# A change to a kernel

A Trainium2 kernel in raw Bass. Each change is traced through the code before it is run; then its result is given, and at the end why.

## The inputs

From the reference program:

~~~python
D_MODEL = 1024
BATCH = 1
SEQ = 256
DEPTH = 2
DEC_BATCH = 8
DEC_SEQ = 4
PAST_LEN = 2048
PAGE_SIZE = 128
N_MIXERS = 2
N_A_LAYERS = (DEPTH + 1) // 2
N_B_LAYERS = DEPTH // 2
D_RNN = D_MODEL
N_RG_BLOCKS = 16
RG_BLOCK = D_RNN // N_RG_BLOCKS
RG_CONV_W = 4
RG_C = 8.0
D_CONV = D_MODEL
CONF_CONV_W = 31
N_KEYS = 128
N_EXPERTS = N_KEYS * N_KEYS
N_RHEADS = 8
D_KEY = 256
D_HALF = D_KEY // 2
TOPK = 16
EXPERT_BLOCK = 128
EPS = 1e-6
kernel_name = 'hawk_conformer_peer_hybrid_step'
~~~

The reference program's inputs, by name, type and shape:

~~~text
x_prompt: float32 [1, 256, 1024]
x_sample: float32 [8, 4, 1024]
state_rglru_h: float32 [1, 8, 1024]
state_rglru_conv: float32 [1, 8, 3, 1024]
state_conformer_conv: float32 [1, 8, 30, 1024]
norm_mix: float32 [2, 1024]
norm_ffn: float32 [2, 1024]
norm_final: float32 [1024]
rg_w_in: float32 [1, 1024, 2048]
rg_conv_w: float32 [1, 4, 1024]
rg_conv_b: float32 [1, 1024]
rg_w_a: float32 [1, 16, 64, 64]
rg_b_a: float32 [1, 1024]
rg_w_i: float32 [1, 16, 64, 64]
rg_b_i: float32 [1, 1024]
rg_lambda: float32 [1, 1024]
rg_w_out: float32 [1, 1024, 1024]
cf_w_pw1: float32 [1, 1024, 2048]
cf_b_pw1: float32 [1, 2048]
cf_dw_w: float32 [1, 31, 1024]
cf_dw_b: float32 [1, 1024]
cf_ln_g: float32 [1, 1024]
cf_ln_b: float32 [1, 1024]
cf_w_pw2: float32 [1, 1024, 1024]
cf_b_pw2: float32 [1, 1024]
peer_w_q: float32 [2, 1024, 2048]
peer_sub_keys: float32 [2, 8, 2, 128, 128]
peer_u: float32 [2, 16384, 1024]
peer_v: float32 [2, 16384, 1024]
~~~

## The kernel

This version passes the check below. Parts that the changes do not touch are left out, as marked.

~~~python
from contextlib import ExitStack
import concourse.bass as bass
from concourse import mybir
ALU = mybir.AluOpType
ACT = mybir.ActivationFunctionType
AX_X = mybir.AxisListType.X
F32 = mybir.dt.float32
F32R = mybir.dt.float32r
BF16 = mybir.dt.bfloat16
U32 = mybir.dt.uint32
P = 128
D = 1024
CH = D // P
TP = 256
NSEQ, SL = 8, 4
TS = NSEQ * SL
T = TP + TS
RG_W, CF_W = 4, 31
SIDE_TAPS = 14
HEADS, KEYS, TOPK = 8, 128, 16
GROUPS = 2 * HEADS
PICKS = HEADS * TOPK
EPS = 1e-6
RG_C = 8.0
LOWEST = -3.0e38
DEPTH = 2
SLOTS = 4
LANDS = 2
LEAD = 3
HELD = 90
HS = 38
BLOCKS = ((0, HS), (HS, HELD), (HELD, HELD + HS))
IN0, IN_N = 0, 16
OUT0, OUT_N = 16, 8
Q0, Q_N = 24, 16
UA0 = 40
STREAM_V = ((104, 1), (136, 3), (232, 1), (264, 1))
HT = 64
def stream_u(e):
    k = e - HT
    return UA0 + e if k < 0 else 136 + 3 * (k // 2) + 1 + k % 2
def stream_v(e, half):
    start, stride = STREAM_V[2 * (e // HT) + half]
    return start + stride * (e % HT // 2)
def layer_slabs():
    slabs = [("IN", r, r - IN0) for r in range(IN_N)]
    slabs += [("OUT", r, r - OUT0) for r in range(OUT0, OUT0 + OUT_N)]
    slabs += [("Q", r, r - Q0) for r in range(Q0, Q0 + Q_N)]
    slabs += [("U", stream_u(e), e) for e in range(HELD)]
# ... lines 50 to 58 left out
LAYER = layer_slabs()
SLABS = len(LAYER)
TOTAL = DEPTH * SLABS
PASSES = 4
PASS_HALF = (1, 0, 1, 0)
PASS_ENDS = [max(r for r, s in enumerate(LAYER) if s[0] == "V" and s[3] == p) for p in range(PASSES)]
PASS_STARTS = [min(r for r, s in enumerate(LAYER) if s[0] == "V" and s[3] == p) for p in range(PASSES)]
V_AT = [r for r, s in enumerate(LAYER) if s[0] == "V"]
V_INDEX = {r: i for i, r in enumerate(V_AT)}
U_INDEX = {r: i for i, r in enumerate(r for r, s in enumerate(LAYER) if s[0] == "U")}
PAIRS = len(V_INDEX)
RAW = 6
POOL_END = 46
BY_POOL = [n % SLABS < POOL_END and not LEAD <= n % SLABS < Q0 + RAW + LEAD for n in range(TOTAL)]
GTOK = (12, 8, 12)
GCH = [T // t for t in GTOK]
GATE0 = [sum(GCH[:b]) for b in range(len(BLOCKS))]
GATES = sum(GCH)
ROUTED = 76
def gate_schedule():
    at = []
    for b in range(len(BLOCKS)):
        kind = [(s[0], s[2] // HELD * 2 + (s[2] % HELD >= HS)) if s[0] in "UV" else None for s in LAYER]
        made = max(r for r, k in enumerate(kind) if k == ("U", b))
        first = ROUTED if b == 0 else made + 1
        last = min(r for r, k in enumerate(kind) if k == ("V", b)) - 4
        if b == 1:
            first = min(r for r, k in enumerate(kind) if k == ("V", 0))
        room = [1.5 if LAYER[r][0] == "V" else 2.3 for r in range(first, last + 1)]
        total, done, r = sum(room), 0.0, first - 1
        for c in range(GCH[b]):
            while done <= total * c / GCH[b] and r < last:
                r += 1
                done += room[r - first]
            at.append(r)
    return at
ONEHOTS_AT = gate_schedule()
LATE = (4, 5, 6, 7, 0, 1, 2, 3)
USE_IN, USE_Q, USE_U, USES = 0, 8, 8 + (Q_N - RAW) // 2, 8 + (Q_N - RAW) // 2 + 64
X_OUT, X_ALL = 8, 8 + 4 * PASSES
SUM_MIX, SUM_FFN, SUM_PIVOT, SUM_MEAN, SUM_VAR, SUM_FINAL = (0, 2), (1, 6), 3, 4, 5, 7
SQ_ACT = {0: 4, 1: 12, 2: 16, 5: 24, 6: 32, 7: 36}
SQ_DVE = {0: 4, 2: 5, 7: 6}
SRC_LRU, SRC_FFN, SRC_FINAL = 0, (CH, 2 * CH), 3 * CH
PIVOT = 4
PUB_MIX, PUB_OUT, PUB_RAW, PUB_FFN = (0, 4), (1, 5), (2, 6), (3, 7)
READS = 2 * (CH - 1)
CF_STORES = 1 + CH
TERMS = 3
SCORED = 9
ADDED = 5
TURN_AT = (72, 74)
EXP_AT = (54, 67, 73)
PICKS_AT = (73, 75)
COLS, _n = {}, 0
for _name, _w in (("norm_mix", 16), ("norm_ffn", 16), ("norm_final", 8), ("rg_conv_w", 32),
                  ("rg_conv_b", 8), ("rg_b_a", 8), ("rg_b_i", 8), ("rg_lambda", 8),
                  ("cf_b_pw1", 16), ("cf_dw_w", CF_W * 8), ("cf_dw_b", 8), ("cf_ln_g", 8),
                  ("cf_ln_b", 8), ("cf_b_pw2", 8), ("state_h", 64), ("state_conv", 192)):
    COLS[_name] = _n
    _n += _w
NCOL = _n
EXT = TP + RG_W - 1 + NSEQ * (SL + RG_W - 1)
EXT_S = TP + RG_W - 1
ZEXT = TP + CF_W - 1 + NSEQ * (SL + CF_W - 1)
ZEXT_S = TP + CF_W - 1
ZROW = SL + CF_W - 1
def build(nc, x0, stream, cols_d, keys_d, blocks_d, cstate_d, y_d, h_d, rgc_d, cfp_d, cfs_d):
    with ExitStack() as ctx:
        def sb(name, shape, dt=F32):
            return ctx.enter_context(nc.sbuf_tensor(name, shape, dt))
        def sem(name):
            return ctx.enter_context(nc.semaphore(name))
# ... lines 132 to 151 left out
        def view(base, lo, *dims):
            n = 1
            for d in dims:
                n *= d
            v = base[:, lo:lo + n]
            names = "abcd"[:len(dims)]
            if len(dims) > 1:
                v = v.rearrange(f"p ({' '.join(names)}) -> p {' '.join(names)}",
                                **dict(zip(names, dims)))
            return v
        CT = CH * T
# ... lines 163 to 169 left out
        z_ext = view(flat, 0, CH, ZEXT)
# ... lines 171 to 179 left out
        Q_SLOT, TOP_SLOT, SCORE_SLOT = 16, 44, 48
        q_t = view(flat, Q_SLOT * T, GROUPS, T)
        TOPS = (2 * GROUPS + 4) * TOPK
# ... lines 183 to 186 left out
        CAND_SLOT, SQ_SLOT = 64, 82
# ... lines 188 to 190 left out
        B, C, E = 0, 2048, 4096
# ... lines 192 to 211 left out
        def onehot_views(b, buf):
            base, tok, n = 2 * (C, B)[buf], GTOK[b], BLOCKS[b][1] - BLOCKS[b][0]
            j = view(work_b, base, tok // 2, KEYS, 2)
            mask = view(work_b, base + tok * KEYS, tok // 2, n, 2)
            terms = [view(work_b, base + tok * (KEYS + (k + 1) * n), tok // 2, n, 2) for k in range(TERMS)]
            assert tok * (KEYS + (TERMS + 1) * n) <= 4096
            return j, mask, terms
        ps = ctx.enter_context(nc.psum_tensor("ps", [P, 8, 512], F32))
        LIN, NORM, GBANK, ACC = 0, 2, 2, 4
        SMP_BANK = 7
        def score_bank(u):
            return 2 + u % 5
        def out_bank(n):
            return (LIN, LIN + 1, ACC)[n % 3]
        def pair_bank(n):
            return (LIN, LIN + 1, 6, 7)[n % 4]
        def gate_bank(j):
            return (2, 3, 5, 6, 7)[j % 5]
# ... lines 230 to 233 left out
        slab_used = sem("slab_used")
        evacuated = [sem("evacuated_0"), sem("evacuated_1")]
# ... lines 236 to 240 left out
        x_updated = sem("x_updated")
# ... lines 242 to 249 left out
        act_hi_ready = sem("act_hi_ready")
        act_lo_ready = sem("act_lo_ready")
        act_read = sem("act_read")
# ... lines 253 to 277 left out
        glu_ready = sem("glu_ready")
# ... lines 279 to 288 left out
        stored = sem("stored")
# ... lines 290 to 292 left out
        def pairs(v):
            return v.rearrange("p a (n two) -> p a n two", two=2)
        def per_token(v, shape):
            return v.rearrange("p (a two) -> p a two", two=2).unsqueeze(2).to_broadcast(shape)
        def of_token(v, t):
            return v[:, t // 2, :, t % 2]
        def col(name, c, n=1):
            return cols[:, COLS[name] + c:COLS[name] + c + n]
        def lo_ready(n):
            made = BY_POOL[:n + 1].count(BY_POOL[n])
            return (lo_by_pool if BY_POOL[n] else lo_by_dve), made
        def slots_of(r):
            e = LAYER[r][2] % HELD
            return slice(e, e + (1 if LAYER[r][0] == "U" else 2))
        def block_of(r):
            e = LAYER[r][2]
            return 2 * (e // HELD) + (e % HELD >= HS)
        @block.sync
        def _(sp):
            for n in range(TOTAL):
                if n >= LANDS:
                    ready, count = lo_ready(n - LANDS)
                    sp.wait_ge(ready, count)
                place = n // SLABS * SLABS + LAYER[n % SLABS][1]
                sp.dma_start(land[:, n % LANDS, :], stream[place]).then_inc(landed[n % LANDS], 16)
                if n == 0:
                    sp.dma_start(cols[:, :], cols_d).then_inc(loaded, 16)
                if n == 1:
                    for half in range(2):
                        h4 = slice(4 * half, 4 * half + 4)
                        sp.dma_start(x[:, h4, :], x0[:, h4, :]).then_inc(x_in[half], 16)
                if n == LANDS:
                    sp.wait_ge(consts_ready, 3)
                    for m in range(2):
                        for b in range(2):
                            sp.dma_start(blocks[64 * b:64 * b + 64, m, :, 64 * b:64 * b + 64],
                                         blocks_d[m, b]).then_inc(loaded_l, 16)
                    sp.dma_start(keys, keys_d[0]).then_inc(loaded_l, 16)
            for c in range(CH):
                sp.wait_ge(src_ready, SRC_FINAL + c + 1)
                sp.dma_start(y_d[:, c, :], sq[:, c, :]).then_inc(stored, 16)
            sp.wait_ge(stored, 16 * (CH + CF_STORES))
            sp.wait_ge(states_out, 32)
        @block.gpsimd
        def _(pool):
# ... lines 338 to 346 left out
            def wide_weights():
                pool.wait_ge(slab_used, max(r for r in V_AT if block_of(r) == 1) + 1)
                pool.wait_ge(loaded, 16)
                nc.gpsimd.memset(wide_w, 0.0).then_inc(wide_ready, 1)
                pool.wait_ge(wide_ready, 1)
                taps = cols[:, COLS["cf_dw_w"]:COLS["cf_dw_w"] + CF_W * CH].rearrange("p (k c) -> p c k", c=CH)
                for t in range(SL):
                    nc.gpsimd.tensor_copy(wide_w[:, :, t, t:t + CF_W], taps).then_inc(wide_ready, 1)
            for n in range(TOTAL):
                if BY_POOL[n]:
# ... lines 357 to 363 left out
        def _(act):
            def tap_diagonals(c):
                for k in range(SIDE_TAPS):
                    if c:
                        act.wait_ge(tap_added, SIDE_TAPS * (c - 1) + k + 1)
                    nc.scalar.activation(diag[:, k, :], ident[:, :], ACT.Copy,
                                         scale=col("cf_dw_w", k * CH + c)).then_inc(diag_ready, 1)
            def side_taps(c):
                act.wait_ge(glu_ready, c + 1)
                if c >= 2:
                    act.wait_ge(cv_ready, c - 1)
                for s in range(2):
                    k = SIDE_TAPS + s
                    w, src = col("cf_dw_w", k * CH + c), z_ext[:, c, k:k + TP]
                    if s:
                        ins = nc.scalar.activation(cv_side[:, c % 2, s, :], src, ACT.Copy, scale=w)
                    else:
                        ins = nc.scalar.activation(cv_side[:, c % 2, s, :], src, ACT.Identity, scale=w,
                                                   bias=col("cf_dw_b", c))
                ins.then_inc(side_ready, 1)
            def store_state(n):
                if n == 0:
                    act.wait_ge(evacuated[1], USES + USE_Q)
                    act.dma_start(cfp_d, z_ext[:, :, ZEXT_S - (CF_W - 1):ZEXT_S]).then_inc(stored, 16)
                elif n <= CH:
                    c = n - 1
                    act.dma_start(cfs_d[:, c], z_ext[:, c, ZEXT_S:ZEXT].rearrange(
                        "p (s w) -> p s w", s=NSEQ)[:, :, SL:]).then_inc(stored, 16)
            def split(n):
                if n >= TOTAL:
                    return
                m = n % SLOTS
                act.wait_ge(landed[n % LANDS], 16 * (n // LANDS) + 16)
                if n >= SLOTS:
                    act.wait_ge(slab_used, n - SLOTS + 1)
                nc.scalar.copy(w_hi[:, m, :], land[:, n % LANDS, :]).then_inc(w_hi_ready, 1)
            def square(c, x_count):
                act.wait_ge(x_updated, x_count)
                nc.scalar.activation(sq[:, c, :], x[:, c, :], ACT.Square).then_inc(sq_act, 1)
            def root(n):
                act.wait_ge(summed, n + 1)
                nc.scalar.activation(rstd[:, :], ps[:, NORM, 0:T], ACT.Sqrt, bias=EPS,
                                     scale=1.0 / D).then_inc(std_ready, 1)
            def raw_hi(c, name, c0):
                nc.scalar.activation(act_hi[:, c, :], x[:, c, :], ACT.Copy,
                                     scale=col(name, c0 + c)).then_inc(act_hi_ready, 1)
            def publish(ready, base):
                for c in range(CH):
                    act.wait_ge(ready, base + c + 1)
                    nc.scalar.copy(act_hi[:, c, :], sq[:, c, :]).then_inc(act_hi_ready, 1)
            def layer(L):
                base = L * SLABS
                use = L * USES
                def used(r):
                    act.wait_ge(slab_used, base + r + 1)
                if L:
                    for c in range(4):
                        act.wait_ge(x_updated, X_ALL * L - 3 + c)
                        raw_hi(c, "norm_mix", CH)
                    for c in range(4):
                        square(c, X_ALL * L - 3 + c)
                else:
                    act.wait_ge(loaded, 16)
# ... lines 427 to 439 left out
                if L == 0:
                    for n in range(IN_N):
# ... lines 442 to 444 left out
                        if n < CH:
                            c = n
                            if n == 0:
                                act.wait_ge(prefix_ready, 1)
                            act.wait_ge(evacuated[n % 2], use + USE_IN + n // 2 + 1)
                            w, b = col("rg_conv_w", c), col("rg_conv_b", c)
                            nc.scalar.activation(xc[:, c, 0:TP], ext[:, c, 0:TP], ACT.Identity, bias=b, scale=w)
# ... lines 452 to 477 left out
                    for k in range(2):
                        act.wait_ge(evacuated[k], use + USE_Q)
                    for half in range(2):
                        part = gate[:, 4 * half:4 * half + 4, :]
                        nc.scalar.activation(part, part, ACT.Gelu_apprx_tanh).then_inc(gelu_ready, 1)
                    publish(src_ready, SRC_LRU)
                else:
                    for n in range(IN_N):
                        split(base + IN0 + n + LEAD)
                        if n % 2:
                            tap_diagonals(n // 2)
# ... lines 489 to 493 left out
                        nc.scalar.activation(glu_gate[:, c % 2, :], glu_gate[:, c % 2, :], ACT.Sigmoid,
                                             bias=col("cf_b_pw1", CH + c)).then_inc(evacuated[0], 1)
                        if c == CH - 1:
                            act.wait_ge(summed, SUM_PIVOT + 1)
# ... lines 498 to 505 left out
                    act.wait_ge(summed, SUM_MEAN + 1)
                    nc.scalar.activation(mean, ps[:, ACC, 0:T], ACT.Copy,
                                         scale=1.0 / D).then_inc(std_ready, 1)
                    act.wait_ge(var_ready, 1)
                    nc.scalar.activation(rstd[:, :], var, ACT.Sqrt, bias=EPS).then_inc(std_ready, 1)
                    for c in range(CH):
                        act.wait_ge(scaled, c + 1)
                        nc.scalar.activation(sq[:, c, :], cv[:, c, :], ACT.Silu,
                                             bias=col("cf_ln_b", c),
                                             scale=col("cf_ln_g", c)).then_inc(silu_ready, 1)
                        act.wait_ge(silu_ready, c + 1)
                        nc.scalar.copy(act_hi[:, c, :], sq[:, c, :]).then_inc(act_hi_ready, 1)
                for n in range(OUT_N):
                    split(base + OUT0 + n + LEAD)
                    if n:
                        square(n - 1, X_ALL * L + n)
                for c in range(CH):
                    if c < CH - 1:
                        act.wait_ge(act_read, READS * L + c + 1)
                    else:
                        act.wait_ge(x_updated, X_ALL * L + X_OUT)
                    raw_hi(c, "norm_ffn", L * CH)
                square(CH - 1, X_ALL * L + X_OUT)
                def scores_out(b):
                    for u in (2 * b, 2 * b + 1):
                        act.wait_ge(scored, SCORED * L + u + 1)
                        nc.scalar.copy(scores[u % 2][:, 4 * b:4 * b + 4, :].rearrange("p g k -> p (g k)"),
                                       ps[:, score_bank(u), :]).then_inc(scores_copied, 1)
                    if b == 3:
                        act.wait_ge(scored, SCORED * (L + 1))
                        nc.scalar.copy(scores[2].rearrange("p g k -> p (g k)"),
                                       ps[:, SMP_BANK, :]).then_inc(scores_copied, 1)
                for n in range(Q_N):
                    split(base + Q0 + n + LEAD)
                    if n == 0:
                        root(SUM_FFN[L])
                    if n == RAW - 1:
                        for c in range(CH):
                            act.wait_ge(src_ready, SRC_FFN[L] + c + 1)
                            if c < CH - 1:
                                act.wait_ge(act_read, READS * L + CH - 1 + c + 1)
                            else:
                                used(Q0 + RAW - 1)
                            nc.scalar.copy(act_hi[:, c, :], sq[:, c, :]).then_inc(act_hi_ready, 1)
                    if n % 4 == 1 and n > 1:
                        scores_out(n // 4 - 1)
                    if n >= RAW:
                        used(Q0 + n)
                        nc.scalar.copy(q_t[:, n, :], ps[:, LIN + n % 2, 0:T]).then_inc(evacuated[n % 2], 1)
                    if L == 1:
                        store_state(n)
                    elif n == 0:
                        act.wait_ge(states_ready, 3 + CH)
                        act.dma_start(h_d, h_last[:, :, :]).then_inc(states_out, 16)
                    elif n == 2:
                        act.dma_start(rgc_d, rg_last[:, :, :, :]).then_inc(states_out, 16)
                if L == 1:
                    act.wait_ge(stored, 16 * CF_STORES)
                for r in range(UA0, SLABS):
                    kind = LAYER[r][0]
                    if r + 1 < SLABS and LAYER[r + 1][0] == "V":
                        v, b = V_INDEX[r + 1], block_of(r + 1)
                        ring = 2 * (v % 2)
                        if v >= 2:
                            act.wait_ge(slab_used, base + V_AT[v - 2] + 1)
                        elif L:
                            act.wait_ge(slab_used, base)
                        act.wait_ge(gated, GATES * L + GATE0[b] + GCH[b])
                        nc.scalar.copy(g_hi[:, ring:ring + 2, :],
                                       hidden[:, slots_of(r + 1), :]).then_inc(g_hi_ready, 1)
                    split(base + r + LEAD)
                    if r == SLABS - 5 and L == 0:
                        act.wait_ge(x_updated, X_ALL - 4)
                        for c in range(4, CH):
                            raw_hi(c, "norm_mix", CH)
                    if r == PASS_STARTS[3] and L == 0:
                        act.dma_start(keys, keys_d[1]).then_inc(loaded_l, 16)
                        act.dma_start(cstate, cstate_d).then_inc(loaded_l, 16)
                    if r == UA0 + 1:
                        scores_out(3)
                    for u in range(2):
                        if r == PICKS_AT[u]:
                            act.wait_ge(picks_turned, 2 * L + u + 1)
                            nc.scalar.copy(picks[:, :, u * P:u * P + P],
                                           ps[:, ACC + u, 0:3 * P].rearrange("p (k t) -> p k t", k=3)
                                           ).then_inc(picks_copied, 1)
                    for u in range(3):
                        if r == EXP_AT[u]:
                            act.wait_ge(best_ready, 3 * L + u + 1)
                            powers = picks_tok[:, u, 2, :] if u < 2 else picks_smp[:, 2, :]
                            nc.scalar.activation(powers, powers, ACT.Exp).then_inc(exp_ready, 1)
                    if kind == "U":
# ... lines 598 to 608 left out
                        nc.scalar.activation(hidden[:, e % HELD, :], ps[:, LIN + U_INDEX[r] % 2, 0:T],
                                             ACT.Gelu_apprx_tanh).then_inc(evacuated[U_INDEX[r] % 2], 1)
            split(0)
            split(1)
# ... lines 613 to 618 left out
        def _(pe):
            def column_sum(src, ready, count, bank, chunks=CH):
                for c in range(chunks):
                    pe.wait_ge(ready, count + c + 1)
                    mm = nc.tensor.matmul(ps[:, bank, 0:T], ones[:, :], src[:, c, :],
                                          start=(c == 0), stop=(c == chunks - 1))
                mm.then_inc(summed, 1)
            def sum_chunk(c, start, stop):
                return nc.tensor.matmul(ps[:, NORM, 0:T], ones[:, :], sq[:, c, :], start=start, stop=stop)
            def late_sum(n, early):
                if early:
                    pe.wait_ge(sq_dve, SQ_DVE[n])
                    for c in range(4, CH):
                        sum_chunk(c, c == 4, False)
                else:
                    for c in range(4):
                        pe.wait_ge(sq_act, SQ_ACT[n] - 3 + c)
                        mm = sum_chunk(c, False, c == 3)
                    mm.then_inc(summed, 1)
            def three_terms(out, wsl, slot, hi, lo, start, stop):
                nc.tensor.matmul(out, w_hi[:, slot, wsl], hi, start=start, stop=False)
                nc.tensor.matmul(out, w_lo[:, slot, wsl], hi, start=False, stop=False)
                return nc.tensor.matmul(out, w_hi[:, slot, wsl], lo, start=False, stop=stop)
# ... lines 642 to 654 left out
            def v_slab(L, r):
# ... lines 656 to 661 left out
                def term(ii, c):
                    return three_terms(ps[:, ACC + c, 0:T], slice(ii * 512 + c * P, ii * 512 + c * P + P), m,
                                       g_hi[:, ring + ii, :], g_lo[:, ring + ii, :],
                                       first and ii == 0, last and ii == 1)
                if first or last:
                    for c in range(4):
                        if first and p:
                            pe.wait_ge(x_updated, X_ALL * L + X_OUT + 4 * (p - 1) + c + 1)
                        term(0, c)
                        mm = term(1, c)
# ... lines 672 to 679 left out
            def expand(L, b, c):
                g = GATES * L + GATE0[b] + c
                pe.wait_ge(onehots_ready, g + 1)
                if g >= 2:
                    pe.wait_ge(gated, g - 1)
                j, mask, terms = onehot_views(b, g % 2)
                n = BLOCKS[b][1] - BLOCKS[b][0]
                for t in range(GTOK[b]):
                    for k in range(TERMS):
                        mm = nc.tensor.matmul(ps[:, GBANK + g % 2, t * n:(t + 1) * n], of_token(j, t),
                                              of_token(terms[k], t), start=(k == 0), stop=(k == TERMS - 1))
                mm.then_inc(expanded, 1)
            def conv_taps(c):
                pe.wait_ge(glu_ready, c + 1)
                if c >= 2:
                    pe.wait_ge(taps_read, c - 1)
                for k in range(SIDE_TAPS):
                    pe.wait_ge(diag_ready, SIDE_TAPS * c + k + 1)
                    nc.tensor.matmul(ps[:, NORM + c % 2, 0:TP], diag[:, k, :], z_ext[:, c, k:k + TP],
                                     start=(k == 0), stop=(k == SIDE_TAPS - 1)).then_inc(tap_added, 1)
            def gate_blocks(c):
                if c == 0:
                    pe.wait_ge(loaded_l, 16 * 5)
                pe.wait_ge(conv_done, c + 1)
                for m in range(2):
                    j = 2 * c + m
                    if j >= 5:
                        pe.wait_ge(block_read, j - 4)
                    nc.tensor.matmul(ps[:, gate_bank(j), 0:T], blocks[:, m, c, :], xc[:, c, :],
                                     start=True, stop=True).then_inc(block_done, 1)
            def first_out(L):
                base = L * SLABS + OUT0
                for k in range(2):
                    pe.wait_ge(evacuated[k], L * USES + USE_Q)
                for n in range(3):
                    ready, at = lo_ready(base + n)
# ... lines 716 to 723 left out
            def score(L, b):
# ... lines 725 to 728 left out
                if b:
                    for k in range(2):
                        pe.wait_ge(evacuated[k], L * USES + USE_Q + 2 * b + 2 - RAW // 2)
                for u in (2 * b, 2 * b + 1):
                    if u >= 5:
# ... lines 734 to 744 left out
            def turn_picks(L, u):
                pe.wait_ge(consts_ready, 5)
                pe.wait_ge(picks_ready, 3 * L + u + 1)
                pe.wait_ge(scores_copied, SCORED * (L + 1))
                for kind in range(3):
                    mm = nc.tensor.transpose(ps[:, ACC + u, kind * P:kind * P + P], picks_tok[:, u, kind, :],
                                             ident[:, :])
                mm.then_inc(picks_turned, 1)
# ... lines 753 to 842 left out
        def _(dve):
            steps = [0]
            V = nc.vector
            def did(ins):
                steps[0] += 1
                ins.then_inc(step, 1)
            def settle():
                dve.wait_ge(step, steps[0])
            def invert(n):
                dve.wait_ge(std_ready, n + 1)
                did(V.reciprocal(rstd[:, :], rstd[:, :]))
                settle()
            def raw_lo(c, name, c0, published, order=range(CH)):
                dve.wait_ge(act_hi_ready, published * CH + order.index(c) + 1)
                V.scalar_tensor_tensor(out=act_lo[:, c, :], in0=x[:, c, :], scalar=col(name, c0 + c),
                                       in1=act_hi[:, c, :].bitcast(F32), op0=ALU.mult,
                                       op1=ALU.subtract).then_inc(act_lo_ready, 1)
            def normed(name, c0, chunks=range(CH)):
                for c in chunks:
                    V.scalar_tensor_tensor(out=sq[:, c, :], in0=x[:, c, :], scalar=col(name, c0 + c),
                                           in1=rstd[:, :], op0=ALU.mult,
                                           op1=ALU.mult).then_inc(src_ready, 1)
            def publish(n, chunks=range(CH)):
                for c in chunks:
                    dve.wait_ge(act_hi_ready, n * CH + c + 1)
                    V.tensor_tensor(act_lo[:, c, :], sq[:, c, :], act_hi[:, c, :].bitcast(F32),
                                    ALU.subtract).then_inc(act_lo_ready, 1)
# ... lines 870 to 901 left out
            def seqs(v):
                return v.rearrange("p (s w) -> p s w", s=NSEQ)
            def rg_mixer():
                def evacuate(n):
                    c, out = n % CH, ps[:, out_bank(n), 0:T]
                    dve.wait_ge(slab_used, IN0 + n + 1)
                    if n < CH:
                        V.tensor_tensor(ext[:, c, RG_W - 1:EXT_S], out[:, 0:TP], rstd[:, 0:TP], ALU.mult)
                        ins = V.tensor_tensor(seqs(ext[:, c, EXT_S:EXT])[:, :, RG_W - 1:], seqs(out[:, TP:T]),
                                              seqs(rstd[:, TP:T]), ALU.mult)
                    else:
                        ins = V.tensor_tensor(gate[:, c, :], out, rstd[:, :], ALU.mult)
                    ins.then_inc(evacuated[n % 2], 1)
                def conv(c):
                    dve.wait_ge(tap_first, c + 1)
# ... lines 917 to 929 left out
                def squares(half):
                    h4 = slice(4 * half, 4 * half + 4)
                    dve.wait_ge(lru_act, CH + 4 * (half + 1))
                    did(V.tensor_tensor(tmp[:, h4, :], a_g[:, h4, :], a_g[:, h4, :], ALU.mult))
                    settle()
                    V.scalar_tensor_tensor(out=u_g[:, h4, :], in0=tmp[:, h4, :], scalar=1.0,
                                           in1=u_g[:, h4, :], op0=ALU.add,
                                           op1=ALU.mult).then_inc(lru_dve, 1)
# ... lines 938 to 953 left out
                for c in range(CH):
                    V.tensor_copy(rg_last[:, c, 1:, :],
                                  seqs(ext[:, c, EXT_S:EXT])[:, :, SL:]).then_inc(states_ready, 1)
                h0 = col("state_h", 0, 64).rearrange("p (c s) -> p c s", c=CH)
                carry = view(work_f, E, CH, NSEQ)
# ... lines 959 to 986 left out
            def conformer():
                def gate_in(c):
                    dve.wait_ge(slab_used, SLABS + IN0 + 2 * c + 1)
                    if c >= 2:
                        dve.wait_ge(evacuated[1], USES + USE_IN + c - 1)
                    V.tensor_tensor(glu_gate[:, c % 2, :], ps[:, pair_bank(2 * c), 0:T], rstd[:, :],
                                    ALU.mult).then_inc(gate_scaled, 1)
                def glu(c):
                    dve.wait_ge(slab_used, SLABS + IN0 + 2 * c + 2)
                    if c:
                        dve.wait_ge(evacuated[1], USES + USE_IN + c)
                    did(V.tensor_tensor(half_in, ps[:, pair_bank(2 * c + 1), 0:T], rstd[:, :], ALU.mult))
                    settle()
                    dve.wait_ge(evacuated[0], USES + USE_IN + c + 1)
                    b = col("cf_b_pw1", c)
                    V.scalar_tensor_tensor(out=z_ext[:, c, CF_W - 1:ZEXT_S], in0=half_in[:, 0:TP],
                                           scalar=b, in1=glu_gate[:, c % 2, 0:TP],
                                           op0=ALU.add, op1=ALU.mult).then_inc(glu_ready, 1)
                    V.scalar_tensor_tensor(
                        out=seqs(z_ext[:, c, ZEXT_S:ZEXT])[:, :, CF_W - 1:],
                        in0=seqs(half_in[:, TP:T]), scalar=b, in1=seqs(glu_gate[:, c % 2, TP:T]),
                        op0=ALU.add, op1=ALU.mult).then_inc(evacuated[1], 1)
                def tap(c, k, dst, add):
                    return V.scalar_tensor_tensor(out=dst, in0=z_ext[:, c, k:k + TP],
                                                  scalar=col("cf_dw_w", k * CH + c), in1=add,
                                                  op0=ALU.mult, op1=ALU.add)
                def conv(c):
                    dve.wait_ge(glu_ready, c + 1)
                    dve.wait_ge(evacuated[1], USES + USE_IN + c + 1)
                    shape = [P, NSEQ, SL, ZROW]
                    did(V.tensor_tensor(conv_prod, seqs(z_ext[:, c, ZEXT_S:ZEXT]).unsqueeze(2).to_broadcast(shape),
# ... lines 1018 to 1046 left out
                def centre(c):
                    dve.wait_ge(std_ready, SUM_PIVOT + 1)
                    dve.wait_ge(cv_ready, c + 1)
                    V.tensor_tensor(cv[:, c, :], cv[:, c, :], pivot, ALU.subtract).then_inc(centred, 1)
# ... lines 1051 to 1053 left out
                split_lo(SLABS + IN0 + 1 + LEAD)
                dve.wait_ge(wide_ready, 1 + SL)
                gate_in(1)
                glu(0)
                for c in range(CH):
                    if c < CH - 1:
                        split_lo(SLABS + IN0 + 2 * c + 2 + LEAD)
                    if c < CH - 1:
                        glu(c + 1)
# ... lines 1063 to 1072 left out
                def level(c):
                    did(V.tensor_tensor(cv[:, c, :], cv[:, c, :], mean, ALU.subtract))
                dve.wait_ge(centred, CH)
                level(0)
                level(1)
                invert(SUM_VAR)
                for c in range(CH):
                    V.tensor_tensor(cv[:, c, :], cv[:, c, :], rstd[:, :], ALU.mult).then_inc(scaled, 1)
                    if c + 2 < CH:
                        level(c + 2)
                    if c >= 2:
                        publish(PUB_OUT[1], range(c - 2, c - 1))
                    settle()
                publish(PUB_OUT[1], range(CH - 2, CH))
            def add_projection(L):
                for n in range(OUT_N):
                    split_lo(L * SLABS + OUT0 + n + LEAD)
                    dve.wait_ge(slab_used, L * SLABS + OUT0 + n + 1)
                    bias = 0.0 if L == 0 else col("cf_b_pw2", n)
                    V.scalar_tensor_tensor(out=x[:, n, :], in0=ps[:, out_bank(n), 0:T], scalar=bias,
                                           in1=x[:, n, :], op0=ALU.add, op1=ALU.add).then_inc(x_updated, 1)
                    if 2 <= n < 2 + ADDED:
                        c = n - 1
                        dve.wait_ge(sq_act, SQ_ACT[SUM_FFN[L]] - CH + c + 1)
                        if ADDED * L + c > 1:
                            dve.wait_ge(sq_added, ADDED * L + c - 1)
                        V.tensor_tensor(sq[:, 0, :], sq[:, 0, :], sq[:, c, :], ALU.add).then_inc(sq_added, 1)
                    for c in (range(0, 5) if n == 6 else range(5, CH) if n == 7 else ()):
                        raw_lo(c, "norm_ffn", L * CH, PUB_RAW[L])
            def split_lo(n):
                if n >= TOTAL or BY_POOL[n]:
                    return
                k = n % SLOTS
                dve.wait_ge(w_hi_ready, n + 1)
                V.tensor_tensor(w_lo[:, k, :], land[:, n % LANDS, :], w_hi[:, k, :].bitcast(F32),
                                ALU.subtract).then_inc(lo_by_dve, 1)
            def first_level(L, u, g0):
                s, tv, ti = scores[u], top_v[u], top_i[u]
                four = range(g0, g0 + 4)
                for g in four:
                    ins = V.max(tv[:, g, 0:8], s[:, g, :])
                did(ins)
                settle()
                for g in four:
                    V.max_index(ti[:, g, 0:8], tv[:, g, 0:8], s[:, g, :])
                    ins = V.match_replace(s[:, g, :], tv[:, g, 0:8], s[:, g, :], LOWEST)
                did(ins)
                settle()
                for g in four:
                    ins = V.max(tv[:, g, 8:16], s[:, g, :])
                did(ins)
                settle()
                for g in four:
                    ins = V.max_index(ti[:, g, 8:16], tv[:, g, 8:16], s[:, g, :])
                did(ins)
            def second_level(L, u, next_lo):
                H = cand[u].shape[1]
# ... lines 1130 to 1200 left out
            def soften(L, u):
                H = cand[u].shape[1]
                out = picks_tok[:, u, 2, :] if u < 2 else picks_smp[:, 2, :]
                gates, total = out.rearrange("p (h k) -> p h k", h=H), head_sum[:, u * HEADS:u * HEADS + H]
                dve.wait_ge(exp_ready, 3 * L + u + 1)
                did(V.tensor_reduce(total, gates, AX_X, ALU.add))
                settle()
                did(V.reciprocal(total, total))
                settle()
                V.tensor_tensor(gates, gates, total.unsqueeze(2).to_broadcast([P, H, TOPK]),
                                ALU.mult).then_inc(picks_ready, 1)
# ... lines 1212 to 1227 left out
            def apply(L, b, c):
                g = GATES * L + GATE0[b] + c
                lo, hi = BLOCKS[b]
                if c == 0:
                    for k in range(2):
                        dve.wait_ge(evacuated[k], L * USES + USE_U + hi // 2)
                dve.wait_ge(expanded, g + 1)
                tok = hidden[:, lo % HELD:lo % HELD + hi - lo, c * GTOK[b]:(c + 1) * GTOK[b]]
                V.tensor_tensor(tok, ps[:, GBANK + g % 2, 0:GTOK[b] * (hi - lo)].rearrange(
                    "p (t i) -> p i t", t=GTOK[b]), tok, ALU.mult).then_inc(gated, 1)
            def add_acc(L, p):
                for c in range(4):
                    if c < 3:
                        dve.wait_ge(acc_done, 3 * (PASSES * L + p) + c + 1)
                    else:
                        dve.wait_ge(slab_used, SLABS * L + PASS_ENDS[p] + 1)
                    dst = x[:, 4 * PASS_HALF[p] + c, :]
                    V.tensor_tensor(dst, ps[:, ACC + c, 0:T], dst, ALU.add).then_inc(x_updated, 1)
                    if L == 0 and p == PASSES - 1:
                        for k in (() if c == 0 else (c - 1,) if c < 3 else (2, 3)):
                            raw_lo(k, "norm_mix", CH, PUB_MIX[1], LATE)
            def peer(L):
                base = L * SLABS
                def raw_q(n):
                    dve.wait_ge(slab_used, base + Q0 + n + 1)
                    V.tensor_tensor(q_t[:, n, :], ps[:, out_bank(n), 0:T], rstd[:, :],
                                    ALU.mult).then_inc(raw_read, 1)
                for n in range(RAW):
                    split_lo(base + Q0 + n + LEAD)
                    if n == 0:
                        invert(SUM_FFN[L])
                    if n == 2:
                        normed("norm_ffn", L * CH, range(0, 4))
                    if n == 3:
                        normed("norm_ffn", L * CH, range(4, CH))
                    if n == RAW - 1:
                        publish(PUB_FFN[L])
                    raw_q(n)
                lo_next, skipped = [base + POOL_END], [0]
                def next_lo():
                    split_lo(lo_next[0])
                    lo_next[0] += 1
                def some_lo():
                    skipped[0] += 1
                    if skipped[0] % 4 == 0:
                        next_lo()
                for b in range(4):
                    for u in range(2):
                        dve.wait_ge(scores_copied, SCORED * L + 2 * b + u + 1)
                        first_level(L, u, 4 * b)
                dve.wait_ge(scores_copied, SCORED * (L + 1))
                first_level(L, 2, 0)
                did(V.tensor_copy(iota_rep, iota[:, :].unsqueeze(2).to_broadcast([P, KEYS, 2])))
                second_level(L, 0, next_lo)
                second_level(L, 1, next_lo)
                soften(L, 0)
                second_level(L, 2, some_lo)
                soften(L, 1)
                soften(L, 2)
                dve.wait_ge(picks_ready, 3 * L + 3)
                settle()
                for kind in range(3):
                    did(V.transpose(picks[:, kind, TP:T], picks_smp[:, kind, :]))
                next_lo()
                dve.wait_ge(picks_copied, 2 * L + 2)
                settle()
# ... lines 1294 to 1301 left out
                made, applied = 0, 0
                first = lo_next[0] - base - LEAD
                for r in range(first, SLABS):
                    while applied < GATES and ONEHOTS_AT[applied] + 2 <= r:
                        b = max(k for k in range(len(BLOCKS)) if GATE0[k] <= applied)
                        apply(L, b, applied - GATE0[b])
                        applied += 1
                    if r + 1 < SLABS and LAYER[r + 1][0] == "V":
                        v = V_INDEX[r + 1]
                        ring = 2 * (v % 2)
# ... lines 1312 to 1322 left out
                    if r == SLABS - 6:
                        dve.wait_ge(x_updated, X_ALL * (L + 1) - 4)
                        V.tensor_tensor(sq[:, 4:8, :], x[:, 4:8, :], x[:, 4:8, :], ALU.mult).then_inc(sq_dve, 1)
                    if r == SLABS - 4 and L == 0:
# ... lines 1327 to 1360 left out
def _columns(v):
    return v.reshape(-1, CH, P).transpose(2, 0, 1).reshape(P, -1)
def _linear_slabs(w):
    return w.reshape(CH, P, -1, P).transpose(2, 1, 0, 3).reshape(-1, P, D)
def _layer_slabs(np, w_in, order, w_out, w_q, u, v):
    w_in = _linear_slabs(w_in)[order]
    u = u.reshape(P, P, CH, P).transpose(0, 3, 2, 1).reshape(2, HT, P, D)
    v = v.reshape(2, HT // 2, 2, P, 2, 512).transpose(0, 4, 1, 3, 2, 5).reshape(2, 2, HT // 2, P, D)
    mix = np.concatenate([v[0, 1][:, None], u[1].reshape(HT // 2, 2, P, D)], axis=1).reshape(-1, P, D)
    return [w_in, _linear_slabs(w_out), _linear_slabs(w_q), u[0], v[0, 0], mix, v[1, 0], v[1, 1]]
def kernel(**inputs):
# ... lines 1372 to 1403 left out
    args = [nc.dram_tensor(f"{k}_dram", v.shape, f32, kind="ExternalInput").ap() for k, v in arrays.items()]
    outs = {"y_t": (P, CH, T), "h_t": (P, CH, 1 + NSEQ), "rgc_t": (P, CH, 1 + NSEQ, RG_W - 1),
            "cfp_t": (P, CH, CF_W - 1), "cfs_t": (P, CH, NSEQ, CF_W - 1)}
    args += [nc.dram_tensor(f"{k}_dram", v, f32, kind="ExternalOutput").ap() for k, v in outs.items()]
# ... lines 1408 to 1417 left out
~~~

## The check

Each version is built for the chip and then run in the instruction-level simulator with its race detector on. The run must end, and the outputs must be finite and agree with the reference within bounds. A version can fail by a data race, a semaphore race, a deadlock, NaN or inf, wrong values, a read of memory that it has not written, or a refusal by the build. The simulator fills memory that was never written with NaN and refuses most reads of bytes that still belong to an earlier tile.

## Change 1, to the kernel above

~~~diff
--- before.py
+++ after.py
@@ -74,7 +74,7 @@
 GCH = [T // t for t in GTOK]
 GATE0 = [sum(GCH[:b]) for b in range(len(BLOCKS))]
 GATES = sum(GCH)
-ROUTED = 76
+ROUTED = 77
 def gate_schedule():
     at = []
     for b in range(len(BLOCKS)):
@@ -107,9 +107,9 @@
 TERMS = 3
 SCORED = 9
 ADDED = 5
-TURN_AT = (72, 74)
-EXP_AT = (54, 67, 73)
-PICKS_AT = (73, 75)
+TURN_AT = (74, 75)
+EXP_AT = (55, 68, 74)
+PICKS_AT = (75, 76)
 COLS, _n = {}, 0
 for _name, _w in (("norm_mix", 16), ("norm_ffn", 16), ("norm_final", 8), ("rg_conv_w", 32),
                   ("rg_conv_b", 8), ("rg_b_a", 8), ("rg_b_i", 8), ("rg_lambda", 8),
@@ -321,6 +321,14 @@
                     for half in range(2):
                         h4 = slice(4 * half, 4 * half + 4)
                         sp.dma_start(x[:, h4, :], x0[:, h4, :]).then_inc(x_in[half], 16)
+                for c in range(CH):
+                    if n == SLABS + IN0 + 2 * c + 8:
+                        sp.wait_ge(glu_ready, c + 1)
+                        sp.dma_start(cfs_d[:, c], z_ext[:, c, ZEXT_S:ZEXT].rearrange(
+                            "p (s w) -> p s w", s=NSEQ)[:, :, SL:]).then_inc(stored, 16)
+                if n == SLABS + OUT0 + OUT_N:
+                    sp.wait_ge(glu_ready, CH)
+                    sp.dma_start(cfp_d, z_ext[:, :, ZEXT_S - (CF_W - 1):ZEXT_S]).then_inc(stored, 16)
                 if n == LANDS:
                     sp.wait_ge(consts_ready, 3)
                     for m in range(2):
@@ -381,14 +389,6 @@
                         ins = nc.scalar.activation(cv_side[:, c % 2, s, :], src, ACT.Identity, scale=w,
                                                    bias=col("cf_dw_b", c))
                 ins.then_inc(side_ready, 1)
-            def store_state(n):
-                if n == 0:
-                    act.wait_ge(evacuated[1], USES + USE_Q)
-                    act.dma_start(cfp_d, z_ext[:, :, ZEXT_S - (CF_W - 1):ZEXT_S]).then_inc(stored, 16)
-                elif n <= CH:
-                    c = n - 1
-                    act.dma_start(cfs_d[:, c], z_ext[:, c, ZEXT_S:ZEXT].rearrange(
-                        "p (s w) -> p s w", s=NSEQ)[:, :, SL:]).then_inc(stored, 16)
             def split(n):
                 if n >= TOTAL:
                     return
@@ -515,16 +515,21 @@
                                              scale=col("cf_ln_g", c)).then_inc(silu_ready, 1)
                         act.wait_ge(silu_ready, c + 1)
                         nc.scalar.copy(act_hi[:, c, :], sq[:, c, :]).then_inc(act_hi_ready, 1)
-                for n in range(OUT_N):
-                    split(base + OUT0 + n + LEAD)
-                    if n:
-                        square(n - 1, X_ALL * L + n)
-                for c in range(CH):
+                def raw_ffn(c):
                     if c < CH - 1:
                         act.wait_ge(act_read, READS * L + c + 1)
                     else:
                         act.wait_ge(x_updated, X_ALL * L + X_OUT)
                     raw_hi(c, "norm_ffn", L * CH)
+                for n in range(OUT_N):
+                    if n == OUT_N - 1:
+                        raw_ffn(0)
+                        raw_ffn(1)
+                    split(base + OUT0 + n + LEAD)
+                    if n:
+                        square(n - 1, X_ALL * L + n)
+                for c in range(2, CH):
+                    raw_ffn(c)
                 square(CH - 1, X_ALL * L + X_OUT)
                 def scores_out(b):
                     for u in (2 * b, 2 * b + 1):
@@ -552,12 +557,10 @@
                     if n >= RAW:
                         used(Q0 + n)
                         nc.scalar.copy(q_t[:, n, :], ps[:, LIN + n % 2, 0:T]).then_inc(evacuated[n % 2], 1)
-                    if L == 1:
-                        store_state(n)
-                    elif n == 0:
+                    if L == 0 and n == 0:
                         act.wait_ge(states_ready, 3 + CH)
                         act.dma_start(h_d, h_last[:, :, :]).then_inc(states_out, 16)
-                    elif n == 2:
+                    elif L == 0 and n == 2:
                         act.dma_start(rgc_d, rg_last[:, :, :, :]).then_inc(states_out, 16)
                 if L == 1:
                     act.wait_ge(stored, 16 * CF_STORES)
@@ -1086,7 +1089,11 @@
                 publish(PUB_OUT[1], range(CH - 2, CH))
             def add_projection(L):
                 for n in range(OUT_N):
-                    split_lo(L * SLABS + OUT0 + n + LEAD)
+                    if n < OUT_N - 1:
+                        split_lo(L * SLABS + OUT0 + n + LEAD)
+                    else:
+                        raw_lo(0, "norm_ffn", L * CH, PUB_RAW[L])
+                        raw_lo(1, "norm_ffn", L * CH, PUB_RAW[L])
                     dve.wait_ge(slab_used, L * SLABS + OUT0 + n + 1)
                     bias = 0.0 if L == 0 else col("cf_b_pw2", n)
                     V.scalar_tensor_tensor(out=x[:, n, :], in0=ps[:, out_bank(n), 0:T], scalar=bias,
@@ -1097,8 +1104,10 @@
                         if ADDED * L + c > 1:
                             dve.wait_ge(sq_added, ADDED * L + c - 1)
                         V.tensor_tensor(sq[:, 0, :], sq[:, 0, :], sq[:, c, :], ALU.add).then_inc(sq_added, 1)
-                    for c in (range(0, 5) if n == 6 else range(5, CH) if n == 7 else ()):
-                        raw_lo(c, "norm_ffn", L * CH, PUB_RAW[L])
+                for c in range(2, CH):
+                    raw_lo(c, "norm_ffn", L * CH, PUB_RAW[L])
+                    if c == 4:
+                        split_lo(L * SLABS + OUT0 + OUT_N - 1 + LEAD)
             def split_lo(n):
                 if n >= TOTAL or BY_POOL[n]:
                     return
@@ -1275,6 +1284,7 @@
                     for u in range(2):
                         dve.wait_ge(scores_copied, SCORED * L + 2 * b + u + 1)
                         first_level(L, u, 4 * b)
+                next_lo()
                 dve.wait_ge(scores_copied, SCORED * (L + 1))
                 first_level(L, 2, 0)
                 did(V.tensor_copy(iota_rep, iota[:, :].unsqueeze(2).to_broadcast([P, KEYS, 2])))
~~~

### Trace

1. The hunks, in order.
   - Constants: `ROUTED` 76→77, `TURN_AT` (74,75), `EXP_AT` (55,68,74), `PICKS_AT` (75,76).
   - SP loop: eight `cfs_d` stores and one `cfp_d` store from `z_ext`, on semaphore `stored`, gated by `glu_ready`.
   - ACT: `store_state` and its calls go, and with them the wait on `evacuated[1]`.
   - ACT out phase: `raw_ffn(0)` and `raw_ffn(1)` move ahead of the last `split`. They touch `act_hi`, `act_read`, `act_hi_ready`.
   - ACT Q loop: the layer-0 stores of `h_d` and `rgc_d` keep their places.
   - DVE `add_projection`: `raw_lo` 0 and 1 come before the last evacuation. `split_lo` of slab 26 comes after `raw_lo(4)`.
   - DVE `peer`: one extra `next_lo()` after the eight prompt `first_level` calls.

2. SP `cfs_d` stores. The trigger is `n == SLABS + IN0 + 2*c + 8`, so n-SLABS = 8, 10, ..., 22. The source is `z_ext[:, c, ZEXT_S:ZEXT]`, the sample part. In `glu(c)` one instruction writes the prompt part and increments `glu_ready`; the next writes the sample part and increments `evacuated[1]`. Is the sample part unordered with the store? The new wait alone does not cover it.

3. The same SP iteration first waits `lo_ready(n - LANDS)`, slab SLABS+2c+6. `BY_POOL` excludes offsets 3 to 32, so offsets 6 to 20 are all on `lo_by_dve`. The count for 2c+6 includes slab 2c+5, and DVE issues `split_lo(SLABS + IN0 + 2 * c + 2 + LEAD)`, offset 2c+5, in loop trip c.
   - c=0: `glu(0)` stands before the loop, then `split_lo` of 5. SP waits for 6.
   - c=3: `glu(3)` is in trip 2, `split_lo` of 11 in trip 3. SP waits for 12.
   - c=7: `glu(7)` is in trip 6. Offset 19 is split by `add_projection` n=0 and 20 by n=1. SP at 22 waits for 20.

   So the counted instruction always stands behind both `z_ext` writes of `glu(c)` on the DVE queue. The Trainium skill's PSUM page calls VectorE's queue strict FIFO, and its VectorE page has the next operation start only once the pipe empties, except for one not held. Does completion also follow for an unheld pair? A direct wait lies between as well: `conv(c)` waits `evacuated[1]` at `USES + USE_IN + c + 1`, and `glu(c+1)` waits `evacuated[1]` at `USES + USE_IN + c + 1`. For c below 7, `glu(c+1)` stands after `split_lo` of 2c+5, and offset 2c+6 must follow. Its place is in left-out lines, but trip c's printed order puts `glu(c+1)` before later splits unless one is hidden between. For c=7, offset 20 is in `add_projection`, after all of `conformer`, whose `conv(7)` waits for that evacuation. The sample write is ordered.

4. The history columns of `z_ext` are written in left-out lines, so their writer cannot be named. The new read is ordered behind DVE, and behind ACT through `w_hi_ready`, which `split_lo` waits on. A printed `wide_ready` wait also ties Pool to DVE before `gate_in(1)`. This leaves a small residue.

5. `cfp_d` fires at offset 24, after `glu_ready` ≥ 8. Its columns ZEXT_S-30 to ZEXT_S are the prompt part, written by the very instruction that increments `glu_ready`. Closed.

6. Does SP hang? `glu(c)` needs slabs up to 2c+1, and slabs up to 2c+8 have been issued. By step 3 the wait is already met. `stored` still gets nine increments of 16 (`CF_STORES` = 9), and ACT waits for 144 before the U slabs. Every store is issued by offset 24, while ACT is already past Q slabs then. The later `y_d` increments follow `SRC_FINAL`, after the layer, so they cannot fill that count. By the DMA page only the full 16 of a DMA means that its data landed, and 144 is the full count of all nine.

7. Who could overwrite `z_ext` early? It spans 8·558 = 4464 elements; `q_t` starts at 16·288 = 4608, scores at slot 48. `hidden` slots from 0 are written by ACT only after the 144 wait. Removing the `evacuated[1]` wait from ACT exposes no printed write.

8. ACT out phase. At n=7, `raw_ffn(0)` waits `act_read` at READS·L+1. The chunk's x is final: the n=6 trip ran `square(5, X_ALL*L + 6)`, so x 0 to 5 are updated. Can PE reach slab 23? Its `w_hi` was split at n=4, its `w_lo` at DVE n=4, and bank `out_bank(7)` = LIN+1 was last used by n=4, evacuated already. PE's own increments are in left-out lines, but the wait values are unchanged. ACT then does split(26), `square(6)`, and raw 2 to 7, so the `act_hi_ready` order stays 0 to 7.

9. DVE at n=7 waits for raw 0 and 1, then `slab_used`, then updates x[7]. `square(6)` needs x_updated 7, given at n=6. `raw_ffn(7)` needs 8, given before `raw_lo(2)`. `split_lo(26)` needs ACT's split(26), which precedes `raw_ffn(2)`. No circle. The `lo_by_dve` order 25, 26, 27 holds, since 27 comes in `peer`. `sq_added` at n=2..6 is untouched. Writing `act_lo[0]` early is covered: `raw_hi(0)` signals only after `act_read`. A wait by PE on `square(6)` before slab 23 would close a cycle. PE's lines for that are left out, and chunk 6 is needed only for the FFN sum used at Q n=0.

10. The extra `next_lo()` is slab 46. It needs ACT's split(46), at r=43, hence slab 42 used and Pool's lo of 44. DVE has waited for scores count 8, copied at r=41. ACT trips 41 to 43 show no printed DVE wait, and hidden slots 0 to 2 miss the scores. No hang.

11. All later lo indices rise by one. The upper bound: ACT's split(r+3) precedes the `EXP_AT` wait at r, so lo before `best_ready` may reach 58, 71, 77, against 57, 70, 76 before. Each bound rises by one, as do the indices. The lower bound: `soften(2)` needs ACT at 74, so landed 77, so lo(75); it was 74. `picks_copied` needs ACT at 76, so landed 79, so lo(77); it was 76. Both match the shift. PE turns at 74 and 75, when `picks_ready` 1 and 2 come from `soften(0)` and `soften(1)`. The second turn moves by one and the first by two. The first turn's data are ready before `second_level(2)`, so waiting until 74 blocks nothing: ACT's trip 74, up to its exp, needs of PE only slab 73 used, and `PICKS_AT[0]` = 75 now follows the third exp. Banks ACC and ACC+1 are free until V at 104.

12. `ROUTED` = 77 leaves 77 to 100, 24 places for 24 chunks, about one each, the last at 100. `apply` comes from r+2, so 79 to 102. The first waits evacuated count hi//2 = 19 per parity, slabs up to 77; lo to 81 is done by then. V's `g_hi` copy is at r=103, after `apply` at 102. Block 1 starts at 104, so order is kept. The onehot producers are left out.

13. Weighing: no printed line yields a fault. The riskiest new access is the SP read of the sample columns behind `glu_ready`, closed by `sp.wait_ge(ready, count)` for slab 2c+6. The residue is PE's square wait, the history columns and unseen schedule lines. The forecast is a pass.

Verdict before the run: it passes the check (chance of passing: 85 in 100).

### Result

The version passed the check. It also gave the right result on a Trainium2 chip.

## Why change 1 passed

A near version failed with a data race:

~~~text
RaceCondition: Single-core race (core 0)
READ(x) without proper synchronization with prior op WRITE(x) which is DVE instruction #201, but this READ is only synchronized with DVE instructions through #198.
Prior Instruction I-27040 : DVE TensorScalarPtr wait:S[slab_used]>=23 out=[dt.float32@x_set+1728:[[2304, 128], [1, 288]]] in=[dt.float32@ps_set:[[4096, 128], [1, 288]], 0, dt.float32@x_set+1728:[[2304, 128], [1, 288]]] op0=AluOpType.add reverse0=False op1=AluOpType.add reverse1=False apply_transpose=False is_tensor_scalar_addr=False is_scalar_tensor_tensor=True is_tensor_tensor_scan=False negate_second_output=False  update:S[x_updated]++1
[cut]
~~~

From that version to this one:

~~~diff
--- before.py
+++ after.py
@@ -527,10 +527,8 @@
                         raw_ffn(1)
                     split(base + OUT0 + n + LEAD)
-                    if n == OUT_N - 1:
-                        for c in range(2, CH - 1):
-                            raw_ffn(c)
                     if n:
                         square(n - 1, X_ALL * L + n)
-                raw_ffn(CH - 1)
+                for c in range(2, CH):
+                    raw_ffn(c)
                 square(CH - 1, X_ALL * L + X_OUT)
                 def scores_out(b):
~~~

The risk lies in the early `raw_ffn` calls, since `raw_hi` reads `x[:, c, :]`. For `c < CH - 1` the only wait in `raw_ffn` is on `act_read`, which does not cover DVE's update of chunk 6 of `x`. When trip n=7 begins, `square(5, X_ALL * L + 6)` has proved chunks 0 to 5 updated, so `raw_ffn(0)` and `raw_ffn(1)` are safe. Chunk 6 is proved only by `square(n - 1, X_ALL * L + n)` at n=7, whose `act.wait_ge(x_updated, x_count)` asks for 7. This version runs `for c in range(2, CH): raw_ffn(c)` after it, and `raw_ffn(7)` waits for 8 itself.

The near version ran `for c in range(2, CH - 1): raw_ffn(c)` before that square. Its message names the unordered write: `x_set+1728` is 6·288, chunk 6, with `slab_used` >= 23, which is layer 0, n=6. The read was synchronised only through DVE #198, while the write is #201. The reader is not named; it is likely the activation in `raw_ffn(6)`. The rule comes from the message and the code: a read on another engine needs a wait that covers the write, and `act_read` does not cover the write of chunk 6.

The trace in hindsight. The forecast was right. Steps 8 and 9 decided it: "x 0 to 5 are updated", and `square(6)` before raw 2 to 7; chunk 6's read was never tested by name.

Step 6, "ACT is already past Q slabs then": when SP is at offset 24 it has not yet sent slab 27, and ACT's first Q trip begins with the split of slab 27, so ACT cannot be past the Q slabs. The 144 wait is still safe, because it stands after the whole Q loop.

Steps 11 and 12, "V at 104", "24 places", "last at 100", "r=103", "79 to 102", "Block 1 starts at 104": 104 is a stream place. Printed `layer_slabs` gives U rows 40 to 129. If the left-out lines append, V starts at 130, block 0 has places 77 to 126, the last chunk is at 124, applied at 126, with `g_hi` copied at 129.

Steps 3, 4 and 7 to 12 leaned on left-out lines. The pass settles the doubts over history columns, PE's square wait and the schedule.

To carry over. When an activation is moved earlier among reads of a buffer that another engine updates chunk by chunk, check for each chunk that a wait already passed on the reading engine covers that chunk's update; a wait guarding only the destination does not.
